# A change to a kernel

A Trainium2 kernel in Tile for eight cores. Each change is traced through the code before it is run; then its result is given, and at the end why.

## The inputs

From the reference program:

~~~python
D_MODEL = 1024
BATCH = 1
SEQ = 1024
DEPTH = 1
A_HEADS = 8
A_HEAD_DIM = 64
A_QK = A_HEADS * 2 * A_HEAD_DIM
A_V = A_HEADS * 2 * A_HEAD_DIM
Q_BLOCK = 128
M_HEADS = 4
M_INNER = D_MODEL
M_HEAD_DIM = M_INNER // M_HEADS
CONV_WIDTH = 4
CHUNK = 64
NUM_BUCKETS = 32
MAX_DISTANCE = 128
D_FF = 4 * D_MODEL
N_IN = 2 * A_QK + A_V + 4 * M_INNER + 2 * M_HEADS + 2 * D_MODEL
EPS = 1e-6
kernel_name = "hybrid_diffattn_mlstm_gated_block"
_drawn_inputs = setup_float32
def setup_float32(seed: int = 0) -> dict:
    key = jax.random.key(0)
    ks = jax.random.split(key, 24)
    nrm = lambda k, shape, sc: jax.random.normal(k, shape, jnp.float32) * sc
    gain = lambda k, shape: 1.0 + 0.02 * jax.random.normal(k, shape, jnp.float32)
    return {
        "x": nrm(ks[0], (BATCH, SEQ, D_MODEL), 1.0),
        "c": nrm(ks[1], (BATCH, D_MODEL), 1.0),
        "w_ada": nrm(ks[2], (DEPTH, D_MODEL, 6 * D_MODEL), 0.5 * D_MODEL ** -0.5),
        "b_ada": nrm(ks[3], (DEPTH, 6 * D_MODEL), 0.02),
        "norm_mix_g": gain(ks[4], (DEPTH, D_MODEL)),
        "norm_ffn_g": gain(ks[5], (DEPTH, D_MODEL)),
        "w_in": nrm(ks[6], (DEPTH, D_MODEL, N_IN), D_MODEL ** -0.5),
        "b_igate": nrm(ks[7], (DEPTH, M_HEADS), 0.1),
        "b_fgate": jnp.linspace(3.0, 6.0, M_HEADS, dtype=jnp.float32)[None, :] + nrm(ks[8], (DEPTH, M_HEADS), 0.1),
        "qn_g": gain(ks[9], (DEPTH, A_HEAD_DIM)),
        "kn_g": gain(ks[10], (DEPTH, A_HEAD_DIM)),
        "lam_qk": nrm(ks[11], (DEPTH, 4, A_HEAD_DIM), 0.1),
        "subln_g": gain(ks[12], (DEPTH, 2 * A_HEAD_DIM)),
        "rel_table": nrm(ks[13], (NUM_BUCKETS, A_HEADS), 0.5),
        "conv_w": nrm(ks[14], (DEPTH, CONV_WIDTH, 2 * M_INNER), CONV_WIDTH ** -0.5),
        "conv_b": nrm(ks[15], (DEPTH, 2 * M_INNER), 0.02),
        "mhn_g": gain(ks[16], (DEPTH, M_HEAD_DIM)),
        "w_a": nrm(ks[17], (DEPTH, A_V, D_MODEL), A_V ** -0.5),
        "w_m": nrm(ks[18], (DEPTH, M_INNER, D_MODEL), M_INNER ** -0.5),
        "w_out": nrm(ks[19], (DEPTH, D_MODEL, D_MODEL), D_MODEL ** -0.5),
        "w_ff1": nrm(ks[20], (DEPTH, D_MODEL, D_FF), D_MODEL ** -0.5),
        "w_ff2": nrm(ks[21], (DEPTH, D_FF, D_MODEL), D_FF ** -0.5),
    }
def setup_float32(seed=0):
    import zlib
    import numpy as np
    out = dict(_drawn_inputs(seed))
    spreads = {}
    factors = {'norm_mix_g': 8.0,
     'norm_ffn_g': 6.206,
     'b_igate': 64.0,
     'qn_g': 8.0,
     'kn_g': 8.0,
     'lam_qk': 6.873,
     'subln_g': 32.024,
     'rel_table': 2.852,
     'conv_b': 64.0,
     'mhn_g': 34.288}
    for name, (base, spread) in spreads.items():
        noise = np.random.default_rng([zlib.crc32(name.encode()), seed]).standard_normal(out[name].shape)
        drawn = base * np.exp(spread * noise) if base else spread * noise
        out[name] = __import__('jax').numpy.asarray(drawn.astype(out[name].dtype))
    for name, factor in factors.items():
        out[name] = (out[name] * factor).astype(out[name].dtype)
    return out
def setup_inputs():
    return {k: jnp.asarray(v).astype(jnp.bfloat16) for k, v in setup_float32(0).items()}
~~~

## The kernel

This version passes the check below. Parts that the changes do not touch are left out, as marked.

~~~python
import math
import numpy as np
import concourse.bass as bass
from concourse import mybir
F32 = mybir.dt.float32
F16 = mybir.dt.float16
BF = mybir.dt.bfloat16
AF = mybir.ActivationFunctionType
OP = mybir.AluOpType
AX = mybir.AxisListType
GROUPS = [list(range(8))]
P = 128
EPS = 1e-6
MASKV = -60000.0
def input_shard_spec():
    return {"rel_table": (None, ("core_a", "core_b", "hbm"))}
PAIRS = [[0, 1], [2, 3], [4, 5], [6, 7]]
def _bucket(d):
    if d < 16:
        return d
    v = 16 + int(np.float32(np.log(np.float32(d) / np.float32(16))) / np.float32(math.log(8.0)) * np.float32(16))
    return min(v, 31)
# ... lines 23 to 49 left out
def kernel(tc, ins, outs):
# ... lines 51 to 56 left out
    scr = nc.dram_tensor("bias_scr", [512], F16)
    ex_in = nc.dram_tensor("ex_in", [P, 2048], BF)
    ex_out = nc.dram_tensor("ex_out", [2 * P, 2048], BF)
    pid = nc.sync.partition_id()
    head = pid // 2
    K = 1024
    es = contextlib.ExitStack()
    with es:
        es.enter_context(nc.allow_low_precision(reason="fp16 intermediates"))
        es.enter_context(nc.allow_non_contiguous_dma(reason="column slices"))
        cst = es.enter_context(tc.tile_pool(name="cst", bufs=1))
        bigA = es.enter_context(tc.tile_pool(name="bigA", bufs=1))
        bigB = es.enter_context(tc.tile_pool(name="bigB", bufs=1))
        pers = es.enter_context(tc.tile_pool(name="pers", bufs=1))
        wt = es.enter_context(tc.tile_pool(name="wt", bufs=1))
        mid = es.enter_context(tc.tile_pool(name="mid", bufs=1))
        rot = es.enter_context(tc.tile_pool(name="rot", bufs=2))
        ps = es.enter_context(tc.psum_pool(name="ps", bufs=2))
        def pa(dtype=F32):
            return ps.tile([P, 512 if dtype == F32 else 1024], dtype, tag="a", bufs=2, name="pa")
        def pb(dtype=F32):
            return ps.tile([P, 512 if dtype == F32 else 1024], dtype, tag="b", bufs=2, name="pb")
        def pw():
            return ps.tile([P, 1024], F32, tag="w", bufs=2, name="pw")
        def r2(dtype=F16, name="r2"):
            return rot.tile([P, 1024], dtype, tag="r2", bufs=8, name=name)
        def r4(name="r4"):
            return rot.tile([P, 1024], F32, tag="r4", bufs=2, name=name)
        def after(later, earlier, sync):
            kind = mybir.DependencyClass.Sync if sync else mybir.DependencyClass.NoSync
            tc.add_manual_dep(later.ins, earlier.ins.name, mybir.DependencyInfo(kind, mybir.DependencyReason.DATA), reason="placed by hand")
        LNX, EXT = "natural_log_exp_and_others", "exp_and_others"
        phase = [nc.scalar.preload_act_table_set(LNX)]
        in_phase = []
        def act(*a, **k):
            i = nc.scalar.activation(*a, **k)
            after(i, phase[-1], False)
            in_phase.append(i)
            return i
        def next_phase(name):
            p_ = nc.scalar.preload_act_table_set(name)
            for i in in_phase:
                after(p_, i, False)
            in_phase.clear()
            phase.append(p_)
        mhalf = cst.tile([P, 4], F32, name="mhalf")
        nc.gpsimd.memset(mhalf[:], -0.5)
        epsc = cst.tile([P, 2], F32, name="epsc")
        nc.vector.memset(epsc[:, 0:1], EPS)
        nc.vector.memset(epsc[:, 1:2], 1.0)
        def rstd(o, i, scale, bias=None):
            ln = act(o, i, AF.Ln, bias=epsc[:, 0:1] if bias is None else bias, scale=scale)
            nc.scalar.activation(o, o, AF.Exp, scale=-0.5)
            return ln
        bulk = []
        def paced(o, i, first=None):
            d = nc.sync.dma_start(o, i)
            if len(bulk) >= 3:
                after(d, bulk[-3], True)
            if first is not None:
                after(d, first, True)
            bulk.append(d)
            return d
        c16 = cst.tile([P, 4, P], F16, name="c16")
        R0 = cst.tile([16, P], BF, name="R0")
        Rb = cst.tile([2, P], BF, name="Rb")
        tab = cst.tile([32, 1], BF, name="tab")
        oh = bigA.tile([32, 512], F16, name="oh", offset=60 * K)
        mrow = bigA.tile([1, 512], F32, name="mrow", offset=61 * K)
# ... lines 126 to 129 left out
        xt = [bigA.tile([P, 1024], BF, name=f"x{i}", offset=12288 + i * 2048) for i in range(8)]
        def load_x(i):
            nc.sync.dma_start(xt[i][:], x[0, i * P:(i + 1) * P, :])
        load_x(0)
        wadA = bigA.tile([P, 8, 256], BF, name="wadA", offset=0)
# ... lines 135 to 144 left out
        R = cst.tile([32, P], BF, name="R")
        dup = lambda nm: bass.AP(tensor=ins[nm][0, :].tensor, offset=ins[nm][0, :].offset, ap=[[64, 1], [0, 2], [1, 64]])
        bif = cst.tile([P, 2], BF, name="bif")
        lqb = cst.tile([P, 4, 64], BF, name="lqb")
        c32 = cst.tile([P, 4, P], F32, name="c32")
        win = {}
        woff = 16 * K
        def load_win(nm, base, step=None):
            nonlocal woff
            t = bigB.tile([P, 8, P], BF, name=f"win_{nm}", offset=woff)
            woff += 2048
            nc.sync.dma_start(t[:], w_in[0, :, bass.ds(base + pid * P, P)].rearrange("(k p) n -> p k n", p=P))
            win[nm] = t
        NT = 384
        wtk = bigB.tile([P, 8, NT], BF, name="wtk", offset=16 * K + 6 * 2048)
        wgt = cst.tile([P, 8, 2], BF, name="wgt")
        load_win("mq", 3072)
        for qk in range(2):
# ... lines 163 to 183 left out
        xo = bigA.tile([P, 1024], BF, name="xo", offset=40 * K)
        nc.sync.dma_start(xo[:], x[0, bass.ds(pid * P, P), :])
        wadB = bigA.tile([P, 8, 512], BF, name="wadB", offset=4096)
        bulk.append(nc.sync.dma_start(wadB[:], w_ada[0, :, bass.ds(pid * 512 + 2048, 512)].rearrange("(k p) n -> p k n", p=P)))
        nac = bigA.tile([P, P], F32, name="nac", offset=57408)
        nc.gpsimd.memset(nac[:], 0.0)
        crep = bigA.tile([1, P], F32, name="crep", offset=30 * K)
        nc.gpsimd.memset(crep[:], 0.0)
        idb = cst.tile([P, P], BF, name="idb")
        oneb = cst.tile([P, P], BF, name="oneb")
# ... lines 194 to 197 left out
        p0 = cst.tile([P, 16], F32, name="p0")
        nc.vector.tensor_copy(p0[:], pc[:, 0:16])
        cT, gmix = p0[:, 0:8], p0[:, 8:16]
        cth = cst.tile([P, 8], F32, name="cth")
# ... lines 202 to 204 left out
        cond = cst.tile([P, 8], F16, name="cond")
# ... lines 206 to 211 left out
        mmA = cst.tile([P, 2], F32, name="mmA")
        nc.vector.tensor_copy(mmA[:], pm[:, 0:2])
        modA = cst.tile([P, 8, 2], F32, name="modA")
        with tc.collective(replica_groups=GROUPS, shared_outs=[modA[:]], sems=1) as cc:
# ... lines 216 to 219 left out
        Ga = cst.tile([P, 8], F32, name="Ga")
# ... lines 221 to 223 left out
        frow = bigA.tile([1, 512], F16, name="frow", offset=63 * K)
        nc.vector.tensor_tensor(frow[:], pF[0:1, :], mrow[:], OP.add)
        nc.sync.dma_start(scr[:].unsqueeze(0), frow[:])
        Hk = cst.tile([P, 2, P], F16, name="Hk")
        nc.sync.dma_start(Hk[:], bass.AP(tensor=scr[:].tensor, offset=0, ap=[[1, P], [P, 2], [1, P]]))
        ssx = cst.tile([P, 8], F32, name="ssx")
        rsx = cst.tile([P, 8], F32, name="rsx")
        dgx = []
        later = []
        hT = bigB.tile([P, 8, 1024], F16, name="hT", offset=0)
        for i in range(8):
# ... lines 235 to 240 left out
            t = bigA.tile([P, P], F16, name=f"dgx{i}", offset=28672 + i * 256)
# ... lines 242 to 244 left out
        def transposed(hf, fs, pts):
            for i in range(4):
                for f, pt_ in zip(fs, pts):
                    xmm[0] = nc.tensor.matmul(pt_[:, i * P:(i + 1) * P], lhsT=xt[hf * 4 + i][:, f * P:(f + 1) * P], rhs=dgx[hf * 4 + i][:], start=True, stop=True)
                    if pmm[0] is not None:
                        after(xmm[0], pmm[0], False)
            for f, pt_ in zip(fs, pts):
                o = hT[:, f, hf * 512:(hf + 1) * 512]
                if f % 2 == 0:
                    ev = nc.vector.tensor_scalar(o, pt_, Ga[:, f:f + 1], sh_a[:, f:f + 1], OP.mult, OP.add)
                    if hf == 0:
                        for d in [sq7] + later[4:]:
                            after(d, ev, False)
                else:
                    ev = nc.scalar.activation(o, pt_, AF.Identity, bias=sh_a[:, f:f + 1], scale=Ga[:, f:f + 1])
                    if hf == 0:
                        after(ln7, ev, False)
                    else:
                        in_phase.append(ev)
        def two(t):
            return [t[:, 0:512], t[:, 512:1024]]
        transposed(0, range(8), [pa()[:], pb()[:], pa()[:], pb()[:]] + two(pw()) + two(pw()))
        w3 = {}
        def load_w3(nm, first=None):
            t = wt.tile([P, 8, 1024], BF, name=nm, offset={"w_a": 0, "w_m": 16 * K, "w_out": 32 * K}[nm])
            src = ins[nm][0].rearrange("(k p) n -> p k n", p=P)
            for q in range(4):
                paced(t[:, 2 * q:2 * q + 2], src[:, 2 * q:2 * q + 2], first)
            w3[nm] = t
        load_w3("w_a")
        wf1 = [None] * 8
        def load_wf1(ks, first=None):
            for k in ks:
                if k < 4:
                    t = bigA.tile([P, 4096], BF, name=f"wf1_{k}", offset=k * 8192)
                else:
                    t = bigB.tile([P, 4096], BF, name=f"wf1_{k}", offset=(k - 4) * 8192)
                for q in range(2):
                    paced(t[:, q * 2048:(q + 1) * 2048], ins["w_ff1"][0, k * P:(k + 1) * P, q * 2048:(q + 1) * 2048], first)
                wf1[k] = t
        wf2 = [None] * 8
        def load_wf2(ks, first=None):
            for k in ks:
                if k < 4:
                    t = bigA.tile([P, 4, 1024], BF, name=f"wf2_{k}", offset=32 * K + k * 8192)
                else:
                    t = wt.tile([P, 4, 1024], BF, name=f"wf2_{k}", offset=(k - 4) * 8192)
                for q in range(2):
                    paced(t[:, 2 * q:2 * q + 2], ins["w_ff2"][0, k * 512 + q * 256:k * 512 + (q + 1) * 256, :].rearrange("(a p) n -> p a n", p=P), first)
                wf2[k] = t
        def proj_half(pt_, nm, hf):
            for k in range(8):
                pmm[0] = nc.tensor.matmul(pt_, lhsT=win[nm][:, k], rhs=hT[:, k, hf * 512:(hf + 1) * 512], start=(k == 0), stop=(k == 7))
        us, dgs = [], []
        mqk = bigA.tile([P, 2, 1024], BF, name="mqk", offset=0)
        for qk in range(2):
            u = bigA.tile([P, 1056], BF, name="u", offset=16 * K + qk * 2112)
            nc.vector.memset(u[:, 0:3], 0.0)
            us.append(u)
        def proj_m(qk, hf):
            pp = pb()
            proj_half(pp[:], ("mq", "mk")[qk], hf)
            nc.vector.tensor_copy(us[qk][:, 3 + hf * 512:515 + hf * 512], pp[:])
        def conv(qk, hf):
            sl = slice(hf * 512, (hf + 1) * 512)
            pv = pb()
            for j in range(4):
                nc.tensor.matmul(pv[:], lhsT=dgs[qk][:, j], rhs=us[qk][:, hf * 512 + j:hf * 512 + j + 512], start=(j == 0), stop=(j == 3))
            e = r4("e")
            act(e[:, 0:512], pv[:], AF.Tanh, bias=hcb[:, qk:qk + 1], scale=0.5)
            nc.vector.tensor_scalar(e[:, 512:1024], e[:, 0:512], 1.0, None, OP.add)
            nc.vector.scalar_tensor_tensor(mqk[:, qk, sl], pv[:], cbias[:, qk:qk + 1], e[:, 512:1024], OP.add, OP.mult)
        proj_m(0, 0)
        pR = pb(BF)
        after(nc.tensor.transpose(pR[:, 0:26], R[0:26, :], idb[0:26, 0:26]), pmm[0], False)
        par = cst.tile([P, 26], F32, name="par")
        nc.vector.tensor_copy(par[:], pR[:, 0:26])
        gffn, badB = par[:, 0:8], par[:, 8:12]
        cbias = par[:, 20:22]
        mhn, subln = par[:, 22:23], par[:, 23:24]
        gq = cst.tile([P, 1], F32, name="gq")
        nc.vector.tensor_scalar(gq[:], par[:, 24:25], 0.125, None, OP.mult)
        gk = par[:, 25:26]
        hcb = cst.tile([P, 2], F32, name="hcb")
        nc.vector.tensor_scalar(hcb[:], cbias, 0.5, None, OP.mult)
        blkb = cst.tile([P, P], BF, name="blkb")
        nc.vector.tensor_copy(blkb[:], BLK16)
        I32, TRI, ONE32, MSK = c32[:, 0], c32[:, 1], c32[:, 2], c32[:, 3]
        sel = cst.tile([P, 8], BF, name="sel")
        nc.vector.tensor_tensor(sel[:], I16[:, 0:8], I16[:, 64:72], OP.add)
        nc.vector.tensor_tensor(sel[:], sel[:], I16[:, 96:104], OP.add)
        lamp = cst.tile([P, 2], F32, name="lamp")
        lj = r2(BF, "lj")[:, 0:64]
        for t in range(2):
            nc.vector.scalar_tensor_tensor(lj, lqb[:, 2 * t], 1.0, lqb[:, 2 * t + 1], OP.mult, OP.mult, accum_out=lamp[:, t:t + 1])
        lame = cst.tile([P, 2], F32, name="lame")
        nc.scalar.activation(lame[:], lamp[:], AF.Exp)
        nlam = cst.tile([P, 1], F32, name="nlam")
        nc.vector.scalar_tensor_tensor(nlam[:], lame[:, 1:2], -0.2, lame[:, 0:1], OP.add, OP.subtract)
        for qk in range(2):
            dg = bigA.tile([P, 4, P], BF, name="dg", offset=20608 + qk * K)
            for j in range(4):
                nc.vector.tensor_scalar(dg[:, j], I16, par[:, 12 + qk * 4 + j:13 + qk * 4 + j], None, OP.mult)
            dgs.append(dg)
        qT = pers.tile([P, 1024], F16, name="qT", offset=0)
        kT = pers.tile([P, 1024], F16, name="kT", offset=2 * K)
        def proj_a(qk, hf):
            pp = (pw if hf else pb)()
            proj_half(pp[:, 0:512], ("aq", "ak")[qk], hf)
            sq = r2(BF, "sq")
            nc.scalar.activation(sq[:, 0:512], pp[:, 0:512], AF.Square)
            p2 = pa()
            nc.tensor.matmul(p2[:], lhsT=blkb[:], rhs=sq[:, 0:512], start=True, stop=True)
            rr = r4("rr")[:, 0:512]
            rstd(rr, p2[:], 1.0 / 64)
            nc.vector.scalar_tensor_tensor((kT if qk else qT)[:, hf * 512:(hf + 1) * 512], pp[:, 0:512], (gk if qk else gq[:]), rr, OP.mult, OP.mult)
        va = pers.tile([P, 8, P], F16, name="va", offset=4 * K)
        vm = pers.tile([P, 8, P + 2], BF, name="vm", offset=6 * K)
        nc.vector.memset(vm[:, :, P:P + 2], 1.0)
        smo = pers.tile([P, 8, P], F16, name="smo", offset=8256)
        def token_major(i):
            b1 = pb()
            for k in range(8):
                nc.tensor.matmul(b1[:, 0:NT], lhsT=hT[:, k, i * P:(i + 1) * P], rhs=wtk[:, k, :], start=(k == 0), stop=(k == 7))
            nc.vector.tensor_copy(va[:, i], b1[:, 0:128])
            nc.scalar.activation(vm[:, i, 0:128], b1[:, 128:256], AF.Copy)
            nc.vector.tensor_copy(smo[:, i], b1[:, 256:384])
        ysT = pers.tile([P, 8, P], F16, name="ysT", offset=14400)
        yraw = bigA.tile([P, 8, P], F32, name="yraw", offset=58368)
        yss = mid.tile([P, 8], F32, name="yss")
        def att_scores(qb):
            W = (qb + 1) * P
            pr_, pss_ = [], []
            lsum = rot.tile([P, 4], F32, tag="lsum", bufs=3, name="lsum")
            nm_ = rot.tile([P, 2], F32, tag="nm", bufs=3, name="nm")
# ... lines 380 to 400 left out
        def att_values(qb, lsum, pr_):
            nc.vector.reciprocal(lsum[:, 2:4], lsum[:, 0:2])
            d1 = rot.tile([P, P], F16, tag="dgt", bufs=6, name="d1")
            d2 = rot.tile([P, P], F16, tag="dgt", bufs=6, name="d2")
# ... lines 405 to 407 left out
            for k0 in range(0, qb + 1, 4):
                k1 = min(k0 + 4, qb + 1)
                pt = pa()
                for kb in range(k0, k1):
                    o = pt[:, (kb - k0) * P:(kb - k0 + 1) * P]
                    nc.tensor.matmul(o, lhsT=pr_[0][:, kb * P:(kb + 1) * P], rhs=d1[:], start=True, stop=False)
                    nc.tensor.matmul(o, lhsT=pr_[1][:, kb * P:(kb + 1) * P], rhs=d2[:], start=False, stop=True)
                if k0 == 0:
                    nc.scalar.activation(pT[:, 0:k1 * P], pt[:, 0:k1 * P], AF.Copy)
                else:
                    nc.vector.tensor_copy(pT[:, k0 * P:k1 * P], pt[:, 0:(k1 - k0) * P])
            po = pa()
            for kb in range(qb + 1):
                lastv[0] = nc.tensor.matmul(po[:, 0:P], lhsT=pT[:, kb * P:(kb + 1) * P], rhs=va[:, kb], start=(kb == 0), stop=(kb == qb))
            oj = rot.tile([P, P], BF, tag="hj", name="oj")
            nc.scalar.activation(oj[:], po[:, 0:P], AF.Square, scale=128.0 ** -0.5, accum_out=yss[:, qb:qb + 1])
            nc.vector.tensor_copy(yraw[:, qb], po[:, 0:P])
        att = {}
        def S(qb):
            att[qb] = att_scores(qb)
        def V(qb):
            att_values(qb, *att[qb])
        sg = [pers.tile([P, 8, P], F16, name=f"sg{t}", offset=10304 + t * 2 * K) for t in range(2)]
        def merge_gate(t, hf):
            pp = pw()[:, 0:512]
            proj_half(pp, ("ga", "gm")[t], hf)
            act(sg[t][:, hf * 4:hf * 4 + 4].rearrange("p a b -> p (a b)"), pp, AF.Tanh, scale=0.5)
        transposed(1, range(4), [pa()[:], pa()[:]] + two(pw()))
        proj_m(1, 0)
        transposed(1, range(4, 8), [pa()[:], pa()[:]] + two(pw()))
        proj_a(0, 0)
        proj_m(0, 1)
        proj_a(1, 0)
        proj_m(1, 1)
        gps = pa()
        gts = gps[:, 0:16].rearrange("p (i g) -> p i g", g=2)
        for i in range(8):
            for k in range(8):
                g_ = nc.tensor.matmul(gps[:, 2 * i:2 * i + 2], lhsT=hT[:, k, i * P:(i + 1) * P], rhs=wgt[:, k, :], start=(k == 0), stop=(k == 7))
                after(g_, pmm[0], False)
        proj_a(0, 1)
        fi = mid.tile([P, 8], F32, name="fi")
        zf = mid.tile([P, 8], F32, name="zf")
        nc.vector.tensor_scalar(fi[:], gts[:, :, 0], bif[:, 0:1], None, OP.add)
        nc.vector.tensor_scalar(zf[:], gts[:, :, 1], bif[:, 1:2], None, OP.add)
        az = mid.tile([P, 8], F32, name="az")
        nc.vector.scalar_tensor_tensor(az[:], zf[:], -1.0, zf[:], OP.mult, OP.max)
        ez = mid.tile([P, 8], F32, name="ez")
        nc.scalar.activation(ez[:], az[:], AF.Exp, scale=-1.0)
        lz = mid.tile([P, 8], F32, name="lz")
        act(lz[:], ez[:], AF.Ln, bias=epsc[:, 1:2])
        lf = mid.tile([P, 8], F32, name="lf")
        nc.vector.scalar_tensor_tensor(lf[:], zf[:], 0.0, lz[:], OP.min, OP.subtract)
        pfx = mid.tile([P, 9], F32, name="pfx")
        nc.vector.memset(pfx[:, 0:1], 0.0)
        zz = mid.tile([P, 8], F32, name="zz")
        nc.vector.memset(zz[:], 0.0)
        nc.vector.tensor_tensor_scan(pfx[:, 1:9], lf[:], zz[:], 0.0, OP.add, OP.add)
        pFc = pa()
        nc.tensor.matmul(pFc[:, 0:8], lhsT=TRI, rhs=lf[:], start=True, stop=False)
        nc.tensor.matmul(pFc[:, 0:8], lhsT=ONE32, rhs=pfx[:, 0:8], start=False, stop=True)
        Fc = mid.tile([P, 8], F32, name="Fc")
        nc.vector.tensor_copy(Fc[:], pFc[:, 0:8])
        ac = mid.tile([P, 8], F32, name="ac")
        nc.vector.tensor_tensor(ac[:], fi[:], Fc[:], OP.subtract)
        for g0 in (0, 64, 96):
            nc.vector.tensor_scalar(nac[:, g0:g0 + 8], ac[:], -1.0, None, OP.mult)
        proj_a(1, 1)
        pq = pa()
        nc.tensor.transpose(pq[:, 0:P], nac[:], I32)
        m8 = mid.tile([P, P], F32, name="m8")
        nc.vector.tensor_tensor_scan(m8[:], pq[:, 0:P], zz[:, 0:1].to_broadcast([P, P]), 0.0, OP.min, OP.min)
        pq2 = pa()
        nc.tensor.transpose(pq2[0:1, 0:8], m8[0:8, P - 1:P], I32[0:8, 0:8])
        crow = mid.tile([1, 9], F32, name="crow")
        nc.vector.memset(crow[:, 0:1], 0.0)
        nc.vector.tensor_tensor_scan(crow[:, 1:9], pq2[0:1, 0:8], zz[0:1, :], 0.0, OP.min, OP.min)
        for g0 in (0, 64, 96):
            nc.vector.tensor_copy(crep[:, g0:g0 + 8], crow[:, 0:8])
        next_phase(EXT)
        conv(0, 0)
        token_major(0)
        conv(0, 1)
        S(0)
        conv(1, 0)
        token_major(1)
        conv(1, 1)
        nc.gpsimd.dma_start(ex_in[:, :], mqk[:].rearrange("p a b -> p (a b)"))
        custom_comms.collective(tc, "AllGather", OP.bypass, PAIRS, [ex_in[:, :]], [ex_out[:, :]])
        mF = bigA.tile([P, 2, 2, 1024], BF, name="mF", offset=32 * K)
        mFd = nc.gpsimd.dma_start(mF[:].rearrange("p d a b -> p d (a b)"), ex_out[:, :].rearrange("(d p) n -> p d n", p=P))
        load_w3("w_m", mFd)
        load_w3("w_out")
        S(1)
        token_major(2)
        pq3 = pa()
        nc.tensor.matmul(pq3[:, 0:1], lhsT=crep[:], rhs=ONE32[0:1, 0:1], start=True, stop=True)
        nc.tensor.matmul(pq3[:, 16:25], lhsT=ONE32[0:1, :], rhs=crow[:], start=True, stop=True)
        ncr = mid.tile([P, 10], F32, name="ncr")
        nc.vector.tensor_copy(ncr[:, 0:1], pq3[:, 0:1])
        nc.vector.tensor_copy(ncr[:, 1:10], pq3[:, 16:25])
        nc.vector.tensor_scalar(m8[:], m8[:], ncr[:, 0:1], None, OP.min)
        mp = bigA.tile([P, P], BF, name="mp", offset=57920)
        md = bigA.tile([P, P], F32, name="md", offset=64576)
        nc.vector.tensor_copy(mp[:], m8[:])
        nc.vector.tensor_tensor(md[64:P], m8[64:P], mp[64:P], OP.subtract)
        nc.vector.tensor_copy(mp[64:P], md[64:P])
        nc.vector.tensor_tensor(mp[96:P], md[96:P], mp[96:P], OP.subtract)
        pm = pb()
        for j in range(4):
            for k in range(8):
                nc.tensor.matmul(pm[:, j:j + 1], lhsT=wadB[:, k, j * P:(j + 1) * P], rhs=cond[:, k:k + 1], start=(k == 0), stop=(k == 7))
        mmB = cst.tile([P, 4], F32, name="mmB")
        nc.vector.tensor_tensor(mmB[:], pm[:, 0:4], badB, OP.add)
        modB = cst.tile([P, 8, 4], F32, name="modB")
        with tc.collective(replica_groups=GROUPS, shared_outs=[modB[:]], sems=1) as cc:
            cc.remote_dma_broadcast_einops(modB[:], mmB[:], remote_sem=cc.sems[0], repeat="R p f -> S p R f")
            modw = cc.wait_inc(cc.sems[0], 16, acquire=[modB[:]])
        mB = modB[:].rearrange("p r f -> p (r f)")
        gt_a, sh_f, sc_f, gt_f = mB[:, 0:8], mB[:, 8:16], mB[:, 16:24], mB[:, 24:32]
        Gf = cst.tile([P, 8], F32, name="Gf")
        nc.vector.scalar_tensor_tensor(Gf[:], sc_f, 1.0, gffn, OP.add, OP.mult)
        xoT = pers.tile([P, 8, P], BF, name="xoT", offset=24640)
        pt = pa(BF)
        for f in range(8):
            nc.tensor.transpose(pt[:, f * P:(f + 1) * P], xo[:, f * P:(f + 1) * P], idb[:])
        nc.vector.tensor_copy(xoT[:].rearrange("p a b -> p (a b)"), pt[:])
        V(0)
        S(2)
        token_major(3)
        mskb = bigA.tile([P, P], BF, name="mskb", offset=30 * K + 512)
        nc.vector.tensor_copy(mskb[:], MSK)
        Dg = bigA.tile([P, 8, P], BF, name="Dg", offset=47104)
        for hf in range(2):
            pn = pa()
            for b in range(4):
                i = hf * 4 + b
                nc.tensor.matmul(pn[:, b * P:(b + 1) * P], lhsT=idb[:], rhs=mskb[:], start=True, stop=False)
                nc.tensor.matmul(pn[:, b * P:(b + 1) * P], lhsT=sel[:, i:i + 1].to_broadcast([P, P]), rhs=mp[:], start=False, stop=True)
            for b in range(4):
                i = hf * 4 + b
                nc.scalar.activation(Dg[:, i], pn[:, b * P:(b + 1) * P], AF.Exp, bias=ac[:, i:i + 1])
        pMc = pa()
        nc.tensor.transpose(pMc[:, 0:8], m8[0:8, :], I32[0:8, 0:8])
        fac = mid.tile([P, 4, 8], F32, name="fac")
        nc.vector.scalar_tensor_tensor(fac[:, 0], ac[:], -math.log(64.0), ncr[:, 2:10], OP.add, OP.add)
        nc.vector.tensor_tensor(fac[:, 1], ncr[:, 2:10], ncr[:, 1:9], OP.subtract)
        nc.vector.tensor_tensor(fac[:, 2], pMc[:, 0:8], ncr[:, 1:9], OP.subtract)
        nc.vector.tensor_tensor(fac[:, 3], pMc[:, 0:8], Fc[:], OP.subtract)
        nc.scalar.activation(fac[:].rearrange("p a b -> p (a b)"), fac[:].rearrange("p a b -> p (a b)"), AF.Exp)
        wk, dec, ee, em = fac[:, 0], fac[:, 1], fac[:, 2], fac[:, 3]
        V(1)
        S(3)
        token_major(4)
        kt = bigA.tile([P, 8, 256], BF, name="kt", offset=40 * K + 2048)
        scd = bigA.tile([P, 8, P], BF, name="scd", offset=49152)
        vmw = bigA.tile([P, 8, P + 2], BF, name="vmw", offset=51200)
        comb = bigA.tile([P, 8, P + 1], F32, name="comb", offset=53280)
        um = bigA.tile([P, 8, P], BF, name="um", offset=47104)[:]
        uT = bigA.tile([P, 8, P], BF, name="uT", offset=40 * K)[:]
        ssh = mid.tile([P, 8, 1], F32, name="ssh")
        dd = mid.tile([P, 8], F32, name="dd")
        Cst = [bigA.tile([P, 2, P + 1], F32, name=f"Cst{i}", offset=62464 + 1056 * i) for i in range(2)]
        def ml_keys(hf):
            pk = pb(BF)
            for b in range(4):
                for d in range(2):
                    tr = nc.tensor.transpose(pk[:, b * 256 + d * P:b * 256 + (d + 1) * P], mF[:, d, 1, (hf * 4 + b) * P:(hf * 4 + b + 1) * P], idb[:])
                    after(tr, lastv[0], False)
            nc.scalar.activation(kt[:, hf * 4:hf * 4 + 4].rearrange("p a b -> p (a b)"), pk[:], AF.Copy)
        def ml_scores(hf):
            pS = pb()
            for b in range(4):
                i = hf * 4 + b
                for d in range(2):
                    nc.tensor.matmul(pS[:, b * P:(b + 1) * P], lhsT=mF[:, d, 1, i * P:(i + 1) * P], rhs=mF[:, d, 0, i * P:(i + 1) * P], start=(d == 0), stop=(d == 1))
            nc.vector.scalar_tensor_tensor(scd[:, hf * 4:hf * 4 + 4].rearrange("p a b -> p (a b)"), pS[:], 1.0 / 64, Dg[:, hf * 4:hf * 4 + 4].rearrange("p a b -> p (a b)"), OP.mult, OP.mult)
        prev = []
        def ml_chunk(i):
            if i < 7:
                nc.vector.tensor_scalar(vmw[:, i, 0:P + 1], vm[:, i, 0:P + 1], wk[:, i:i + 1], None, OP.mult)
                pC = pb()
                for d in range(2):
                    nc.tensor.matmul(pC[:, d * 129:(d + 1) * 129], lhsT=kt[:, i, d * P:(d + 1) * P], rhs=vmw[:, i, 0:P + 1], start=True, stop=True)
                c_ = Cst[i % 2][:].rearrange("p d e -> p (d e)")
                if i == 0:
                    nc.vector.tensor_copy(c_, pC[:, 0:258])
                else:
                    nc.vector.scalar_tensor_tensor(c_, Cst[(i - 1) % 2][:].rearrange("p d e -> p (d e)"), dec[:, i:i + 1], pC[:, 0:258], OP.mult, OP.add)
                cb = rot.tile([P, 2, P + 2], BF, tag="Cb", bufs=2, name="Cb")
                nc.scalar.activation(cb[:, :, 0:P + 1], Cst[i % 2][:], AF.Copy)
                prev.append(cb)
            pN = pb()
            nc.tensor.matmul(pN[:, 0:129], lhsT=scd[:, i], rhs=vm[:, i, 0:P + 1], start=True, stop=True)
            nc.scalar.activation(comb[:, i], pN[:, 0:129], AF.Copy)
            if i:
                for d in range(2):
                    nc.tensor.matmul(pN[:, 256:385], lhsT=mF[:, d, 0, i * P:(i + 1) * P], rhs=prev[i - 1][:, d, 0:P + 1], start=(d == 0), stop=(d == 1))
                nc.vector.scalar_tensor_tensor(comb[:, i], pN[:, 256:385], ee[:, i:i + 1], comb[:, i], OP.mult, OP.add)
        def ml_norm(hf):
            h4 = slice(hf * 4, hf * 4 + 4)
            den = comb[:, h4, P]
            nc.vector.scalar_tensor_tensor(dd[:, h4], den, -1.0, em[:, h4], OP.mult, OP.max)
            nc.vector.tensor_tensor(dd[:, h4], den, dd[:, h4], OP.max)
            nc.vector.reciprocal(dd[:, h4], dd[:, h4])
            for i in range(hf * 4, hf * 4 + 4):
                hj = rot.tile([P, P], BF, tag="hj", name="hj")
                nc.vector.scalar_tensor_tensor(um[:, i], comb[:, i, 0:P], dd[:, i:i + 1], smo[:, i], OP.mult, OP.mult)
                nc.scalar.activation(hj[:], comb[:, i, 0:P], AF.Square, scale=dd[:, i:i + 1], accum_out=ssh[:, i, :])
            pt = pb(BF)
            for t in range(4):
                nc.tensor.transpose(pt[:, t * P:(t + 1) * P], um[:, hf * 4 + t], idb[:])
            nc.vector.tensor_scalar(uT[:, h4].rearrange("p a b -> p (a b)"), pt[:, 0:512], mhn, 0.5, OP.mult, OP.mult)
        V(2)
        S(4)
        token_major(5)
        token_major(6)
        V(3)
        S(5)
        token_major(7)
        ml_keys(0)
        ml_keys(1)
        ml_scores(0)
        ml_scores(1)
        smv = smo[:].rearrange("p a b -> p (a b)")
        act(smv, smv, AF.Tanh, scale=0.5)
        nc.vector.tensor_scalar(smv, smv, 0.5, 0.5, OP.mult, OP.add)
        ml_chunk(0)
        V(4)
        ml_chunk(1)
        S(6)
        ml_chunk(2)
        V(5)
        ml_chunk(3)
        S(7)
        v8 = lambda t: t[:, 0:1024].rearrange("p (a b) -> p a b", b=P)
        rsg = [pers.tile([P, 8, P], F16, name=f"rsg{t}", offset=16448 + t * 2 * K) for t in range(2)]
        yrc = pers.tile([P, 8, P], F16, name="yrc", offset=20544)
        rcu = pers.tile([P, 8, P], BF, name="rcu", offset=22592)
        rss = mid.tile([P, 8, 1], F32, name="rss")
        hs = mid.tile([P, 4], F32, name="hs")
        ysn = r2(F16, "ysn")[:, 0:1024].rearrange("p (a b) -> p a b", b=P)
        def ys_norm(hf):
            h4 = slice(hf * 4, hf * 4 + 4)
            after(nc.gpsimd.tensor_scalar(yss[:, h4], yss[:, h4], EPS, None, OP.add), modw, False)
            nc.gpsimd.tensor_tensor(yss[:, h4], yss[:, h4], mhalf[:], OP.pow)
            for qb in range(hf * 4, hf * 4 + 4):
                nc.vector.tensor_scalar(ysn[:, qb], yraw[:, qb], yss[:, qb:qb + 1], None, OP.mult)
            pt = pa(F16)
            for t in range(4):
                nc.tensor.transpose(pt[:, t * P:(t + 1) * P], ysn[:, hf * 4 + t], I16)
            nc.vector.tensor_scalar(ysT[:, h4].rearrange("p a b -> p (a b)"), pt[:, 0:512], subln, 0.4, OP.mult, OP.mult)
        with tc.collective(replica_groups=GROUPS, shared_outs=[rsg[0][:], rsg[1][:], rcu[:], rss[:], yrc[:]], sems=5) as cc:
            def send(o, i, sem):
                return cc.remote_dma_broadcast_einops(o, i, remote_sem=cc.sems[sem], rearrange="R p S f -> S p R f")
            ml_norm(0)
            merge_gate(1, 0)
            ml_chunk(4)
            V(6)
            ml_chunk(5)
            merge_gate(1, 1)
            ml_chunk(6)
            V(7)
            ml_chunk(7)
            ml_norm(1)
            send(rss[:], ssh[:], 1)
            send(rcu[:], uT, 2)
            load_wf1([0, 1, 2, 3], mFd)
            cc.wait_inc(cc.sems[1], 16, acquire=[rss[:]])
            rssv = rss[:].rearrange("p (h t) o -> p h (t o)", t=2)
            nc.vector.tensor_tensor(hs[:], rssv[:, :, 0], rssv[:, :, 1], OP.add)
            nc.vector.tensor_scalar(hs[:], hs[:], 1.0 / 256, EPS, OP.mult, OP.add)
            hsp = nc.gpsimd.tensor_tensor(hs[:], hs[:], mhalf[:], OP.pow)
            ys_norm(0)
            ys_norm(1)
            send(rsg[1][:], sg[1][:], 0)
            send(yrc[:], ysT[:], 3)
            merge_gate(0, 0)
            merge_gate(0, 1)
            send(rsg[0][:], sg[0][:], 4)
            u_in = cc.wait_inc(cc.sems[2], 16, acquire=[rcu[:]])
            cc.wait_inc(cc.sems[0], 16, acquire=[rsg[1][:]])
            cc.wait_inc(cc.sems[3], 16, acquire=[yrc[:]])
            cc.wait_inc(cc.sems[4], 16, acquire=[rsg[0][:]])
        next_phase(LNX)
        load_wf1([4, 5, 6, 7], u_in)
        v4 = lambda t: t[:].rearrange("p (a b) -> p a b", b=P)
        halves = [slice(0, 4), slice(4, 8)]
        def linT(wts, rhs, ks=tuple(range(8))):
            res = []
            for hf in range(2):
                po_ = (pb if hf else pa)()
                for f in range(4):
                    c0 = (hf * 4 + f) * P
                    for k in ks:
                        nc.tensor.matmul(po_[:, f * P:(f + 1) * P], lhsT=wts[:, k, c0:c0 + P], rhs=rhs[:, k], start=(k == ks[0]), stop=(k == ks[-1]))
                res.append(po_)
            return res
        def keep_warm(n):
            pd = pw()
            for _ in range(n):
                nc.tensor.matmul(pd[:, 0:512], lhsT=oneb[:], rhs=w3["w_m"][:, 0, 0:512], start=True, stop=True)
        keep_warm(6)
        ph_ = pb()
        for h in range(4):
            dgt = rot.tile([P, P], F16, tag="dgt", bufs=6, name="dgh")
# ... lines 714 to 719 left out
        load_wf2([0, 1, 2, 3], ymi)
        pM = linT(w3["w_m"], ymT, (0, 2, 4, 6, 1, 3, 5, 7))
        ta = v8(r2(F16, "ta"))
        for s4, po_ in zip(halves, pM):
            nc.vector.scalar_tensor_tensor(ta[:, s4], rsg[1][:, s4], 1.0, v4(po_), OP.add, OP.mult)
        pA = linT(w3["w_a"], yrc)
        mer = v8(r2(F16, "mer"))
        for s4, po_ in zip(halves, pA):
            nc.vector.scalar_tensor_tensor(mer[:, s4], rsg[0][:, s4], 1.0, v4(po_), OP.add, OP.mult)
            nc.vector.tensor_tensor(mer[:, s4], mer[:, s4], ta[:, s4], OP.add)
        load_wf2([4, 5, 6, 7])
        gtb = pers.tile([P, 8, P], F16, name="gtb", offset=10304)[:]
        pg = pw()
        for f in range(8):
            dgt = rot.tile([P, P], F16, tag="dgt", bufs=6, name="dgt")
            nc.vector.tensor_scalar(dgt[:], I16, gt_f[:, f:f + 1], None, OP.mult)
            nc.tensor.matmul(pg[:, f * P:(f + 1) * P], lhsT=ONE16, rhs=dgt[:], start=True, stop=True)
        nc.scalar.activation(gtb.rearrange("p a b -> p (a b)"), pg[:], AF.Copy)
        pO = linT(w3["w_out"], mer)
        x2T = v8(r4("x2T"))
        x2h = v8(r2(F16, "x2h"))
        pss = pw()
        for f in range(8):
            nc.vector.scalar_tensor_tensor(x2T[:, f], pO[f // 4][:, (f % 4) * P:(f % 4 + 1) * P], gt_a[:, f:f + 1], xoT[:, f], OP.mult, OP.add)
            sq = rot.tile([P, P], BF, tag="dgt", bufs=6, name="sq2")
# ... lines 745 to 747 left out
        rsb = mid.tile([P, P], F32, name="rsb")
        rstd(rsb[:], pss[:, 0:P], 1.0 / 1024)
        h2T = v8(r2(F16, "h2T"))
        for f in range(8):
            tmp = rot.tile([P, P], F16, tag="dgt", bufs=6, name="h2")
# ... lines 753 to 758 left out
        hid = pers.tile([P, 32, P], BF, name="hid", offset=0)
# ... lines 760 to 769 left out
        pt = pa(F16)
# ... lines 771 to 773 left out
        every = wt.tile([P, 8192], BF, name="every", offset=32 * K)
# ... lines 775 to 787 left out
        with tc.collective(replica_groups=GROUPS, shared_outs=ev_, sems=4) as cc:
# ... lines 789 to 795 left out
~~~

## The check

Each version is built for the chip and then run in the instruction-level simulator with its race detector on. The run must end, and the outputs must be finite and agree with the reference within bounds. A version can fail by a data race, a semaphore race, a deadlock, NaN or inf, wrong values, a read of memory that it has not written, or a refusal by the build. The simulator fills memory that was never written with NaN and refuses most reads of bytes that still belong to an earlier tile. Tile gives a tile its slot at its first write; tiles of one tag take their slots in the order in which the code first writes them, while other ready work may be reordered; a deadlock over slots is found when the kernel is built.

## Change 1, to the kernel above

~~~diff
--- before.py
+++ after.py
@@ -307,13 +307,15 @@
             nc.vector.tensor_copy(us[qk][:, 3 + hf * 512:515 + hf * 512], pp[:])
         def conv(qk, hf):
             sl = slice(hf * 512, (hf + 1) * 512)
-            pv = pb()
+            pv = pw()[:, 0:512]
             for j in range(4):
-                nc.tensor.matmul(pv[:], lhsT=dgs[qk][:, j], rhs=us[qk][:, hf * 512 + j:hf * 512 + j + 512], start=(j == 0), stop=(j == 3))
-            e = r4("e")
-            act(e[:, 0:512], pv[:], AF.Tanh, bias=hcb[:, qk:qk + 1], scale=0.5)
-            nc.vector.tensor_scalar(e[:, 512:1024], e[:, 0:512], 1.0, None, OP.add)
-            nc.vector.scalar_tensor_tensor(mqk[:, qk, sl], pv[:], cbias[:, qk:qk + 1], e[:, 512:1024], OP.add, OP.mult)
+                nc.tensor.matmul(pv, lhsT=dgs[qk][:, j], rhs=us[qk][:, hf * 512 + j:hf * 512 + j + 512], start=(j == 0), stop=(j == 3))
+            e = r4("e")[:, 0:512]
+            nc.scalar.activation(e, pv, AF.Exp, bias=hcb[:, qk:qk + 1], scale=-1.0)
+            nc.vector.tensor_scalar(e, e, 1e19, 1.0, OP.min, OP.add)
+            act(e, e, AF.Ln)
+            nc.scalar.activation(e, e, AF.Exp, scale=-1.0)
+            nc.vector.scalar_tensor_tensor(mqk[:, qk, sl], pv, cbias[:, qk:qk + 1], e, OP.add, OP.mult)
         proj_m(0, 0)
         pR = pb(BF)
         after(nc.tensor.transpose(pR[:, 0:26], R[0:26, :], idb[0:26, 0:26]), pmm[0], False)
@@ -326,7 +328,7 @@
         nc.vector.tensor_scalar(gq[:], par[:, 24:25], 0.125, None, OP.mult)
         gk = par[:, 25:26]
         hcb = cst.tile([P, 2], F32, name="hcb")
-        nc.vector.tensor_scalar(hcb[:], cbias, 0.5, None, OP.mult)
+        nc.vector.tensor_scalar(hcb[:], cbias, -1.0, None, OP.mult)
         blkb = cst.tile([P, P], BF, name="blkb")
         nc.vector.tensor_copy(blkb[:], BLK16)
         I32, TRI, ONE32, MSK = c32[:, 0], c32[:, 1], c32[:, 2], c32[:, 3]
@@ -435,10 +437,20 @@
         transposed(1, range(4), [pa()[:], pa()[:]] + two(pw()))
         proj_m(1, 0)
         transposed(1, range(4, 8), [pa()[:], pa()[:]] + two(pw()))
+        conv(0, 0)
+        proj_m(0, 1)
+        conv(1, 0)
+        proj_m(1, 1)
         proj_a(0, 0)
-        proj_m(0, 1)
+        conv(0, 1)
         proj_a(1, 0)
-        proj_m(1, 1)
+        conv(1, 1)
+        nc.gpsimd.dma_start(ex_in[:, :], mqk[:].rearrange("p a b -> p (a b)"))
+        custom_comms.collective(tc, "AllGather", OP.bypass, PAIRS, [ex_in[:, :]], [ex_out[:, :]])
+        mF = bigA.tile([P, 2, 2, 1024], BF, name="mF", offset=32 * K)
+        mFd = nc.gpsimd.dma_start(mF[:].rearrange("p d a b -> p d (a b)"), ex_out[:, :].rearrange("(d p) n -> p d n", p=P))
+        load_w3("w_m", mFd)
+        load_w3("w_out")
         gps = pa()
         gts = gps[:, 0:16].rearrange("p (i g) -> p i g", g=2)
         for i in range(8):
@@ -473,6 +485,7 @@
         for g0 in (0, 64, 96):
             nc.vector.tensor_scalar(nac[:, g0:g0 + 8], ac[:], -1.0, None, OP.mult)
         proj_a(1, 1)
+        token_major(0)
         pq = pa()
         nc.tensor.transpose(pq[:, 0:P], nac[:], I32)
         m8 = mid.tile([P, P], F32, name="m8")
@@ -484,22 +497,8 @@
         nc.vector.tensor_tensor_scan(crow[:, 1:9], pq2[0:1, 0:8], zz[0:1, :], 0.0, OP.min, OP.min)
         for g0 in (0, 64, 96):
             nc.vector.tensor_copy(crep[:, g0:g0 + 8], crow[:, 0:8])
-        next_phase(EXT)
-        conv(0, 0)
-        token_major(0)
-        conv(0, 1)
         S(0)
-        conv(1, 0)
         token_major(1)
-        conv(1, 1)
-        nc.gpsimd.dma_start(ex_in[:, :], mqk[:].rearrange("p a b -> p (a b)"))
-        custom_comms.collective(tc, "AllGather", OP.bypass, PAIRS, [ex_in[:, :]], [ex_out[:, :]])
-        mF = bigA.tile([P, 2, 2, 1024], BF, name="mF", offset=32 * K)
-        mFd = nc.gpsimd.dma_start(mF[:].rearrange("p d a b -> p d (a b)"), ex_out[:, :].rearrange("(d p) n -> p d n", p=P))
-        load_w3("w_m", mFd)
-        load_w3("w_out")
-        S(1)
-        token_major(2)
         pq3 = pa()
         nc.tensor.matmul(pq3[:, 0:1], lhsT=crep[:], rhs=ONE32[0:1, 0:1], start=True, stop=True)
         nc.tensor.matmul(pq3[:, 16:25], lhsT=ONE32[0:1, :], rhs=crow[:], start=True, stop=True)
@@ -513,6 +512,8 @@
         nc.vector.tensor_tensor(md[64:P], m8[64:P], mp[64:P], OP.subtract)
         nc.vector.tensor_copy(mp[64:P], md[64:P])
         nc.vector.tensor_tensor(mp[96:P], md[96:P], mp[96:P], OP.subtract)
+        S(1)
+        token_major(2)
         pm = pb()
         for j in range(4):
             for k in range(8):
@@ -527,11 +528,6 @@
         gt_a, sh_f, sc_f, gt_f = mB[:, 0:8], mB[:, 8:16], mB[:, 16:24], mB[:, 24:32]
         Gf = cst.tile([P, 8], F32, name="Gf")
         nc.vector.scalar_tensor_tensor(Gf[:], sc_f, 1.0, gffn, OP.add, OP.mult)
-        xoT = pers.tile([P, 8, P], BF, name="xoT", offset=24640)
-        pt = pa(BF)
-        for f in range(8):
-            nc.tensor.transpose(pt[:, f * P:(f + 1) * P], xo[:, f * P:(f + 1) * P], idb[:])
-        nc.vector.tensor_copy(xoT[:].rearrange("p a b -> p (a b)"), pt[:])
         V(0)
         S(2)
         token_major(3)
@@ -550,21 +546,18 @@
         pMc = pa()
         nc.tensor.transpose(pMc[:, 0:8], m8[0:8, :], I32[0:8, 0:8])
         fac = mid.tile([P, 4, 8], F32, name="fac")
-        nc.vector.scalar_tensor_tensor(fac[:, 0], ac[:], -math.log(64.0), ncr[:, 2:10], OP.add, OP.add)
+        nc.vector.scalar_tensor_tensor(fac[:, 0], ac[:], -math.log(16.0), ncr[:, 2:10], OP.add, OP.add)
         nc.vector.tensor_tensor(fac[:, 1], ncr[:, 2:10], ncr[:, 1:9], OP.subtract)
         nc.vector.tensor_tensor(fac[:, 2], pMc[:, 0:8], ncr[:, 1:9], OP.subtract)
         nc.vector.tensor_tensor(fac[:, 3], pMc[:, 0:8], Fc[:], OP.subtract)
         nc.scalar.activation(fac[:].rearrange("p a b -> p (a b)"), fac[:].rearrange("p a b -> p (a b)"), AF.Exp)
         wk, dec, ee, em = fac[:, 0], fac[:, 1], fac[:, 2], fac[:, 3]
-        V(1)
-        S(3)
-        token_major(4)
         kt = bigA.tile([P, 8, 256], BF, name="kt", offset=40 * K + 2048)
         scd = bigA.tile([P, 8, P], BF, name="scd", offset=49152)
         vmw = bigA.tile([P, 8, P + 2], BF, name="vmw", offset=51200)
         comb = bigA.tile([P, 8, P + 1], F32, name="comb", offset=53280)
         um = bigA.tile([P, 8, P], BF, name="um", offset=47104)[:]
-        uT = bigA.tile([P, 8, P], BF, name="uT", offset=40 * K)[:]
+        uT = bigA.tile([P, 8, P], BF, name="uT", offset=28672)[:]
         ssh = mid.tile([P, 8, 1], F32, name="ssh")
         dd = mid.tile([P, 8], F32, name="dd")
         Cst = [bigA.tile([P, 2, P + 1], F32, name=f"Cst{i}", offset=62464 + 1056 * i) for i in range(2)]
@@ -581,7 +574,7 @@
                 i = hf * 4 + b
                 for d in range(2):
                     nc.tensor.matmul(pS[:, b * P:(b + 1) * P], lhsT=mF[:, d, 1, i * P:(i + 1) * P], rhs=mF[:, d, 0, i * P:(i + 1) * P], start=(d == 0), stop=(d == 1))
-            nc.vector.scalar_tensor_tensor(scd[:, hf * 4:hf * 4 + 4].rearrange("p a b -> p (a b)"), pS[:], 1.0 / 64, Dg[:, hf * 4:hf * 4 + 4].rearrange("p a b -> p (a b)"), OP.mult, OP.mult)
+            nc.vector.scalar_tensor_tensor(scd[:, hf * 4:hf * 4 + 4].rearrange("p a b -> p (a b)"), pS[:], 1.0 / 16, Dg[:, hf * 4:hf * 4 + 4].rearrange("p a b -> p (a b)"), OP.mult, OP.mult)
         prev = []
         def ml_chunk(i):
             if i < 7:
@@ -618,28 +611,30 @@
             for t in range(4):
                 nc.tensor.transpose(pt[:, t * P:(t + 1) * P], um[:, hf * 4 + t], idb[:])
             nc.vector.tensor_scalar(uT[:, h4].rearrange("p a b -> p (a b)"), pt[:, 0:512], mhn, 0.5, OP.mult, OP.mult)
+        V(1)
+        S(3)
+        token_major(4)
+        ml_keys(0)
         V(2)
         S(4)
-        token_major(5)
-        token_major(6)
-        V(3)
-        S(5)
-        token_major(7)
-        ml_keys(0)
         ml_keys(1)
         ml_scores(0)
+        token_major(5)
+        ml_chunk(0)
+        V(3)
         ml_scores(1)
+        ml_chunk(1)
+        S(5)
+        token_major(6)
+        ml_chunk(2)
+        V(4)
+        S(6)
+        token_major(7)
+        next_phase(EXT)
         smv = smo[:].rearrange("p a b -> p (a b)")
         act(smv, smv, AF.Tanh, scale=0.5)
         nc.vector.tensor_scalar(smv, smv, 0.5, 0.5, OP.mult, OP.add)
-        ml_chunk(0)
-        V(4)
-        ml_chunk(1)
-        S(6)
-        ml_chunk(2)
-        V(5)
         ml_chunk(3)
-        S(7)
         v8 = lambda t: t[:, 0:1024].rearrange("p (a b) -> p a b", b=P)
         rsg = [pers.tile([P, 8, P], F16, name=f"rsg{t}", offset=16448 + t * 2 * K) for t in range(2)]
         yrc = pers.tile([P, 8, P], F16, name="yrc", offset=20544)
@@ -647,9 +642,9 @@
         rss = mid.tile([P, 8, 1], F32, name="rss")
         hs = mid.tile([P, 4], F32, name="hs")
         ysn = r2(F16, "ysn")[:, 0:1024].rearrange("p (a b) -> p a b", b=P)
-        def ys_norm(hf):
+        def ys_norm(hf, dep=None):
             h4 = slice(hf * 4, hf * 4 + 4)
-            after(nc.gpsimd.tensor_scalar(yss[:, h4], yss[:, h4], EPS, None, OP.add), modw, False)
+            after(nc.gpsimd.tensor_scalar(yss[:, h4], yss[:, h4], EPS, None, OP.add), dep or modw, False)
             nc.gpsimd.tensor_tensor(yss[:, h4], yss[:, h4], mhalf[:], OP.pow)
             for qb in range(hf * 4, hf * 4 + 4):
                 nc.vector.tensor_scalar(ysn[:, qb], yraw[:, qb], yss[:, qb:qb + 1], None, OP.mult)
@@ -660,30 +655,32 @@
         with tc.collective(replica_groups=GROUPS, shared_outs=[rsg[0][:], rsg[1][:], rcu[:], rss[:], yrc[:]], sems=5) as cc:
             def send(o, i, sem):
                 return cc.remote_dma_broadcast_einops(o, i, remote_sem=cc.sems[sem], rearrange="R p S f -> S p R f")
+            V(5)
             ml_norm(0)
+            S(7)
+            ml_chunk(4)
             merge_gate(1, 0)
-            ml_chunk(4)
+            ml_chunk(5)
             V(6)
-            ml_chunk(5)
+            ml_chunk(6)
             merge_gate(1, 1)
-            ml_chunk(6)
-            V(7)
             ml_chunk(7)
             ml_norm(1)
             send(rss[:], ssh[:], 1)
             send(rcu[:], uT, 2)
+            ys_norm(0)
+            merge_gate(0, 0)
+            V(7)
             load_wf1([0, 1, 2, 3], mFd)
             cc.wait_inc(cc.sems[1], 16, acquire=[rss[:]])
             rssv = rss[:].rearrange("p (h t) o -> p h (t o)", t=2)
             nc.vector.tensor_tensor(hs[:], rssv[:, :, 0], rssv[:, :, 1], OP.add)
             nc.vector.tensor_scalar(hs[:], hs[:], 1.0 / 256, EPS, OP.mult, OP.add)
             hsp = nc.gpsimd.tensor_tensor(hs[:], hs[:], mhalf[:], OP.pow)
-            ys_norm(0)
-            ys_norm(1)
+            merge_gate(0, 1)
             send(rsg[1][:], sg[1][:], 0)
+            ys_norm(1, hsp)
             send(yrc[:], ysT[:], 3)
-            merge_gate(0, 0)
-            merge_gate(0, 1)
             send(rsg[0][:], sg[0][:], 4)
             u_in = cc.wait_inc(cc.sems[2], 16, acquire=[rcu[:]])
             cc.wait_inc(cc.sems[0], 16, acquire=[rsg[1][:]])
@@ -707,7 +704,11 @@
             pd = pw()
             for _ in range(n):
                 nc.tensor.matmul(pd[:, 0:512], lhsT=oneb[:], rhs=w3["w_m"][:, 0, 0:512], start=True, stop=True)
-        keep_warm(6)
+        xoT = pers.tile([P, 8, P], BF, name="xoT", offset=24640)
+        pt = pa(BF)
+        for f in range(8):
+            nc.tensor.transpose(pt[:, f * P:(f + 1) * P], xo[:, f * P:(f + 1) * P], idb[:])
+        nc.vector.tensor_copy(xoT[:].rearrange("p a b -> p (a b)"), pt[:])
         ph_ = pb()
         for h in range(4):
             dgt = rot.tile([P, P], F16, tag="dgt", bufs=6, name="dgh")
~~~

### Trace

**Step 1. Inventory, in diff order.**
- `conv`: PSUM tag "b" becomes tag "w". The tanh form becomes Exp, clamp and add, Ln, Exp(-1). It uses half of an "r4" tile.
- `hcb`: factor 0.5 becomes -1.0.
- The convs, the `ex_in` DMA, the AllGather, `mF` and the loads of `w_m` and `w_out` move ahead of the gate matmuls.
- `token_major(0)` moves up, and `next_phase(EXT)` leaves this place.
- `S(1)` and `token_major(2)` move after `mp`.
- `xoT` leaves the early part.
- `fac[:, 0]` and `scd`: 64 becomes 16.
- `uT`: bigA offset 40K becomes 28672.
- Attention, keys, scores and chunks are interleaved anew. `next_phase(EXT)` now stands before the tanh of `smo`.
- `ys_norm` gains `dep`.
- The collective body is reordered; `V(5)` and `S(7)` enter it.
- `keep_warm(6)` goes, and the `xoT` transposes take its place.

**Step 2. Does the new activation compute the same thing?** `hcb` holds `-cbias`, so `AF.Exp, bias=hcb, scale=-1.0` gives exp(-(pv+cb)). `1e19, 1.0, OP.min, OP.add` gives 1+exp(-z). Ln and then Exp at scale -1 give sigmoid(z). The last line stores z·sigmoid(z). The old line stored z·(1+tanh(z/2)), which is twice that. Both q and k halve, so q·k falls by four, and `scd` goes from 1/64 to 1/16. The state path multiplies k by `vmw`, which is `vm` times `wk`, whose constant goes from -log 64 to -log 16, and later by q. That is the same factor of four, and sqrt(256) is 16. The factors agree.

**Step 3. Can the exponential overflow?** Normalised x with gain near 8 gives projections of spread around 8. Conv weights of spread 0.5 over four taps keep that order, with extreme channels perhaps double. A z near -60 gives about 1e26, below fp32's limit, and `OP.min` cuts it to 1e19. Sigmoid then bottoms at 1e-19, negligible against the rest.

**Step 4. Activation tables.** Ln in `conv` goes through `act`, which is tied to `phase[-1]`, still LNX at all four calls. Each Ln joins `in_phase`, so the later EXT preload follows it. The plain Exp calls can sit under either set: the Trainium skill, in "ScalarE: Activation LUTs", lists exp in both named sets and puts tanh with exp. The remaining printed tanh calls, `smo` and `merge_gate`, are written after `next_phase(EXT)`. `att_scores` is partly left out and cannot be judged.

**Step 5. Are conv's inputs written?** For `conv(0,0)`, j=0 reads columns 0..511 and j=3 reads 3..514. The memset wrote 0..2 and `proj_m(0,0)` wrote 3..514. For hf=1, j=3 reads 515..1026, which `proj_m(qk,1)` writes. `proj_m(0,1)` precedes `conv(0,1)`, and `proj_m(1,1)` precedes `conv(1,1)`. `proj_m(1,0)` precedes `conv(1,0)`.

`us[1]` covers 18496..20608 and the `dg` tiles 20608..22656, over `xt[4]` (20480) and `xt[5]`. Could the earlier conv wait in a circle? Those writes need the last `transposed(1, ...)` matmuls. Those matmuls use tags "a" and "w" and no `dg`, and they stand before `conv(0,0)`. The held "b" tile of `proj_m(1,0)` blocks none of them. No cycle.

**Step 6. PSUM tags.** "w" has two tiles of two banks, "a" and "b" two banks each: eight. `conv` takes one "w" and frees it at its final read, needing no other PSUM tile meanwhile. In `proj_a(0,1)` and `proj_a(1,1)` a "w" is held while one "a" is taken and drained. `gps` holds one "a" while `proj_a(0,1)` takes the other; `fi` and `zf` free the first. The matmul into `pv` spans 512 fp32, one bank.

**Step 7. Tag "b" around the gathered `mF`.** `ml_keys(0)` waits for `mFd`, and `token_major(5)` queues its tile behind it. `mFd` depends on `mqk` and the pair gather, and none of the printed lines makes that depend on `token_major(5)`. `after(tr, lastv[0], False)` points back to `V(1)` for `ml_keys(0)` and `V(2)` for `ml_keys(1)`, both already written. No forward edge appears.

**Step 8. Data order of attention and chunks.** S/V pairs run S0 S1 V0 S2 V1 S3 V2 S4 V3 S5 V4 S6 V5 S7 V6 V7. At most two are open, with three slots of `lsum` and `nm`. `V(4)` has `va` 0..4, and `V(5)` follows `token_major(6)`. `ml_chunk(0)` follows `ml_keys`, `ml_scores(0)`, `fac` and `token_major(0)`. Chunks stay 0..7 in order, so `prev[i-1]` and `Cst[(i-1)%2]` exist, and two "Cb" slots hold i-1 and i. `um` shares 47104 with `Dg`; both `ml_scores` calls precede `ml_norm(0)`. `smo` is complete at `token_major(7)`, before its tanh.

**Step 9. `uT` at 28672..30720.** `dgx0..7` occupy exactly these bytes, last read in `transposed(1, ...)`; `crep` starts at 30720. Then `wf1_3`, at 24576..32768, covers `uT`, and its load is written right after `send(rcu[:], uT, 2)`. Can the load overwrite a source still being sent? Its explicit edges are `mFd` and pacing, so the protection has to be the release of `uT`, which depends on every accessor, the send included. The neighbouring `gtb` on `sg[0]` (pers 10304) is also a reuse of a send source, and received counts there do not prove that one's own send finished, so tracking of the source read is exercised there too. The send needs no weight load after `w_a`, so the blocked load cannot hold it up. This closes on the release.

**Step 10. `xo` and `xoT`.** `xo` now lives at 40960..43008 until after the exchange. `mF` ends at 40960, `kt` starts at 43008, and `uT` has left. `wf2_1` covers the range from 40K, but `load_wf2([0, 1, 2, 3], ymi)` is written after the transposes and waits for release. `xoT` at pers 24640 starts where `rcu` ends, and its first reader is `x2T`, later. A bf16 "a" tile of 1024 is one bank, and the eight transposes fill it before one copy.

**Step 11. The exchange.** `ys_norm(0)` uses columns 0..3, from `V(0)`..`V(3)`; `ys_norm(1)` follows `V(7)`. `ysn` takes its "r2" slot at that first write; beside it live two `S(7)` tiles and short-lived ones, within eight. `hsp` exists before `ys_norm(1, hsp)`, on the same engine. `sg[1]` is complete before its send, as are `sg[0]` and `ysT`. Every core sends `rss` before waiting on `sems[1]`, and semaphore numbers and counts are unchanged, so no cross-core circle forms. `rsg`, `yrc` and `rcu` keep their bytes.

**Step 12. Weighing.** No step ends in a fault. The riskiest new access is the `wf1_3` load over `uT`, closed by Tile's release after the send. A slot cycle in the new interleaving comes next, and the printed allocations show none. The forecast is that this version passes.

Verdict before the run: it passes the check (chance of passing: 79 in 100).

### Result

The version passed the check.

## Why change 1 passed

A near version deadlocked:

~~~text
concourse.bass_interp.DeadlockException: Deadlock detected!
Tile uT_1048 (needed by I-1414, InstTensorScalarPtr from kernel.py::612) is waiting for a slot of tag 'offset=40960 bytes=2048 bufs=1 align_bytes=32' of pool 'bigA' (bufs=1); all of that tag's slots are held by xo_194.
If the tiles on a line above must be live at the same time, raise bufs= for their tag or give some of them another tag.
If tiles on the same bytes must be live at the same time, give one of them other bytes, for example with offset= or a larger ring window.
[cut]
~~~

From that version to this one:

~~~diff
--- before.py
+++ after.py
@@ -313,5 +313,6 @@
             e = r4("e")[:, 0:512]
             nc.scalar.activation(e, pv, AF.Exp, bias=hcb[:, qk:qk + 1], scale=-1.0)
-            act(e, e, AF.Ln, bias=epsc[:, 1:2])
+            nc.vector.tensor_scalar(e, e, 1e19, 1.0, OP.min, OP.add)
+            act(e, e, AF.Ln)
             nc.scalar.activation(e, e, AF.Exp, scale=-1.0)
             nc.vector.scalar_tensor_tensor(mqk[:, qk, sl], pv, cbias[:, qk:qk + 1], e, OP.add, OP.mult)
@@ -557,5 +558,5 @@
         comb = bigA.tile([P, 8, P + 1], F32, name="comb", offset=53280)
         um = bigA.tile([P, 8, P], BF, name="um", offset=47104)[:]
-        uT = bigA.tile([P, 8, P], BF, name="uT", offset=40 * K)[:]
+        uT = bigA.tile([P, 8, P], BF, name="uT", offset=28672)[:]
         ssh = mid.tile([P, 8, 1], F32, name="ssh")
         dd = mid.tile([P, 8], F32, name="dd")
~~~

The riskiest place is the life of `xo`. Change 1 moves its eight transposes into `xoT` from before `V(0)` to after the exchange, so `xo` keeps bigA bytes 40960..43008 while `ml_norm` writes `uT`. Here `uT` has `offset=28672`, bytes 28672..30720. Those belonged to `dgx0..7`, which are last read in `transposed(1, ...)`, well before `ml_norm(0)`. That offset keeps the two lives apart.

The near version kept `uT` at `40 * K`. Its message says `uT_1048` waits for the slot at 40960 and that `xo_194` holds it. The `uT` write stands before the transposes that release `xo`. The return path from those transposes to `uT` is not in the printed part of the message. One printed link is that `pt = pa(BF)` is first written after the tag "a" tiles of the exchange.

In the original kernel both tiles sat on 40960, protected because `xo` was transposed before `V(0)`.

The message gives one slot, held by `xo`; Tile releases it only after every accessor of `xo`, and the last printed ones are the transposes. Tile found it while building, so that run shows nothing about the clamp line, which also differs. How the near version's Ln behaves without the clamp is not run.

On a chip. No chip run of this version is shown, and a pass in the simulator leaves that open.

The trace in hindsight. Step 10 decided it: `xo` stays live until after the exchange and "`uT` has left" its bytes. It did not ask what staying would have done; the ranking put the `wf1_3` load over `uT` first and a slot cycle second.

Step 9 is false in "is written right after `send(rcu[:], uT, 2)`": `ys_norm(0)`, `merge_gate(0, 0)` and `V(7)` stand between. Its offsets recount correctly. Step 5 leaves out `xt[3]`: `us[1]`, from 18496, also lies on its bytes up to 20480. In the printed lines `xt[3]` is last read in `transposed(0, ...)`, so the conclusion of step 5 stands.

Step 11's "within eight" for "r2" rests on left-out lines of `att_scores` and `att_values`, and step 3's size of z is an estimate. Step 9 assumed the release.

The pass shows that none of these three, nor the order on tag "b" in step 7, broke the check in the simulator; it measures neither the slot count nor the size of z.

To carry over. When a change moves a tile's last reader later, list every tile whose bytes overlap its own and check that none must be first written before that reader; here `uT` at `40 * K` collided with the prolonged `xo`.
